# A change to a kernel

A Trainium2 kernel in raw Bass. Each change is traced through the code before it is run; then its result is given, and at the end why.

## The inputs

From the reference program:

~~~python
D_MODEL = 1024
BATCH = 1
SEQ = 128
DEPTH = 2
DEC_BATCH = 1
DEC_SEQ = 512
PAST_LEN = 128
GRID_W = 64
N_DIR = 2
N_ADA = 6
RMS_EPS = 1e-6
N_A_LAYERS = (DEPTH + 1) // 2
N_B_LAYERS = DEPTH // 2
A_HEADS = 8
A_DK = D_MODEL // 16
A_DV = D_MODEL // A_HEADS
A_CHUNK = 64
A_QK = A_HEADS * A_DK
A_V = A_HEADS * A_DV
A_COLS = 2 * A_QK + 2 * A_V + 2 * N_DIR * A_HEADS
B_HEAD_DIM = 64
B_HEADS = D_MODEL // B_HEAD_DIM
B_LORA_W = 64
B_LORA_A = 64
B_LORA_G = 128
B_DECAY_SCALE = 0.606531
B_LN_EPS = 64e-5
D_FF = 128 * ((8 * D_MODEL // 3 + 127) // 128)
N_EXPERTS = 8
TOP_K = 2
D_FF_EXPERT = D_FF // 2
kernel_name = 'bidir_mlstm_rwkv7_prefix_diffusion_step'
~~~

The reference program's inputs, by name, type and shape:

~~~text
x_prompt: float32 [1, 128, 1024]
x_sample: float32 [1, 512, 1024]
state_mlstm_C: float32 [1, 1, 2, 8, 64, 128]
state_mlstm_n: float32 [1, 1, 2, 8, 64]
state_mlstm_m: float32 [1, 1, 2, 8]
state_rwkv_S: float32 [1, 1, 2, 16, 64, 64]
c: float32 [1, 1024]
c_ctx: float32 [1024]
w_ada: float32 [2, 1024, 6144]
b_ada: float32 [2, 6144]
g_norm1: float32 [2, 1024]
g_norm2: float32 [2, 1024]
w_m_in: float32 [1, 1024, 3104]
b_m_in: float32 [1, 3104]
g_m_head: float32 [1, 1024]
w_m_out: float32 [1, 1024, 1024]
mu_rwkv: float32 [1, 6, 1024]
w_rkv: float32 [1, 3, 1024, 1024]
w_decay0: float32 [1, 2, 1024]
w_decay1: float32 [1, 2, 1024, 64]
w_decay2: float32 [1, 2, 64, 1024]
w_iclr0: float32 [1, 2, 1024]
w_iclr1: float32 [1, 2, 1024, 64]
w_iclr2: float32 [1, 2, 64, 1024]
w_gate1: float32 [1, 1024, 128]
w_gate2: float32 [1, 128, 1024]
k_k: float32 [1, 1024]
k_a: float32 [1, 1024]
r_k: float32 [1, 16, 64]
g_ln_x: float32 [1, 1024]
b_ln_x: float32 [1, 1024]
w_rwkv_out: float32 [1, 1024, 1024]
w_ff_gu: float32 [1, 1024, 5632]
w_ff_down: float32 [1, 2816, 1024]
w_router: float32 [1, 1024, 8]
b_router: float32 [1, 8]
w_exp_gu: float32 [1, 8, 1024, 2816]
w_exp_down: float32 [1, 8, 1408, 1024]
g_final: float32 [1024]
~~~

## The kernel

This version passes the check below. Parts that the changes do not touch are left out, as marked.

~~~python
from contextlib import ExitStack
import numpy as np
import concourse.bass as bass
from concourse import mybir
F32 = mybir.dt.float32
ALU = mybir.AluOpType
ACT = mybir.ActivationFunctionType
AX = mybir.AxisListType
P = 128
D = 1024
KT = D // P
LAT, CTX = 512, 128
# ... lines 13 to 16 left out
AH, DK, DV = 8, 64, 128
CH = TOK // P
BH, HD = 16, 64
# ... lines 20 to 28 left out
RING = 3
# ... lines 30 to 38 left out
for _name, _w in (("in_scale", IN_TILES), ("eps", 1), ("ln_eps", 1), ("kk_back", 1), ("ident", 128), ("ones", 128), ("headones", 128), ("headmean", 128), ("center", 128),
                  ("neg0", 128), ("neg1", 128), ("strict0", 128), ("within", 4 * HD), ("off", 6 * HD), ("eye64", HD),
# ... lines 41 to 45 left out
VEC = {}
# ... lines 47 to 53 left out
class Steps:
    def __init__(self, sem, names):
        self.sem, self.names, self.at = sem, names, {n: k + 1 for k, n in enumerate(names)}
        assert len(self.at) == len(names)
        self.next = 0
    def done(self, ins, name):
        assert self.names[self.next] == name, (self.names[self.next], name)
        self.next = (self.next + 1) % len(self.names)
        ins.then_inc(self.sem, 1)
    def wait(self, eng, name, lap=0):
        eng.wait_ge(self.sem, lap * len(self.names) + self.at[name])
# ... lines 65 to 76 left out
def mlstm_steps():
# ... lines 78 to 83 left out
    for n, (c, kind) in enumerate(VK):
# ... lines 85 to 124 left out
LEVELS = (4, 8, 16, 32, 64)
OFF = {2: 0, 4: 1, 8: 2, 16: 3, 32: 4, 64: 5}
UNITS = 2 * C64
PAIRS = (((0, 2, 4, 6), (1, 3, 5, 7)), ((10, 12, 14, 16), (11, 13, 15, 17)), ((8, 18), (9, 19)))
PIECES = [(k, i) for i in range(3) for k in ("GK", "GB")] + [("V", 0)] + [(k, i) for i in range(3) for k in ("KB", "Q", "MV")]
BYACT = ("V", "KB", "Q", "MV")
PREP = {"pe": ["w0", "a0", "w1", "a1", "knorm", "gate", "bonus"],
        "act": ["thw0", "tha0", "sqk", "thw1", "tha1", "knln", "knorm", "e10", "e20", "pend0", "e11", "e21", "pend1", "gate"],
        "dve": ["c0", "f0", "kd0", "kmax", "kk", "b0", "R0", "Q0", "K0", "B0", "c1", "f1", "kd1", "b1", "R1", "Q1", "K1", "B1", "kds", "rk", "rkk", "yb"]}
# ... lines 134 to 140 stand in the diff
        "dve": [n for i in range(3) for n in (f"PT{i}", f"RW{i}")]}
RUN = {"f": [(t, t + 1) for t in range(7)], "b": [(17 - t, 16 - t) for t in range(7)], "cf": [(8, 9), (9, None)], "cb": [(19, 18), (18, None)]}
ROWS = [("f", "b", 0), ("cf", "cb", 0), ("f", "b", 1), ("f", "b", 2), ("cf", "cb", 1)] + [("f", "b", t) for t in range(3, 7)]
CHAIN = {"pe": ["in0"] + [n for k, (fa, bd, t) in enumerate(ROWS) for n in ([f"{fa}{t}", f"{bd}{t}"] if k != 1 else []) + (["cf0", "cb0"] if k == 0 else []) + ([f"in{k + 1}"] if 0 < k < 8 else [])] + ["y"], "act": [f"{fa}{t}" for fa, bd, t in ROWS],
         "dve": [f"{bd}{t}" for fa, bd, t in ROWS]}
LAST = {"pe": ["yc", "var"], "act": ["sq", "ln", "std"], "dve": ["y", "yn", "yg"]}
HT = TOK // 2
# ... lines 148 to 161 left out
def build(nc, A):
    with ExitStack() as ctx:
# ... lines 164 to 180 left out
        PS = ctx.enter_context(nc.psum_tensor("PS", [P, 8, 512], F32))
        psf = PS[:].rearrange("p b n -> p (b n)")
        def cst(name, rows=slice(0, P)):
            a, w = CONST[name]
            return const[rows, a:a + w]
# ... lines 186 to 190 left out
        class Region:
            def __init__(self):
                self.at = 0
            def __call__(self, *shape):
                n = int(np.prod(shape))
                v = arena[:, self.at:self.at + n]
                self.at += n
                assert self.at <= NA, self.at
# ... lines 199 to 214 left out
        vaug_at = r.at
# ... lines 216 to 219 left out
        r.at = vaug_at + ADA_SLOTS * KT * 256 + 2 * 256
# ... lines 221 to 255 left out
        def late_tile(group, q, kt):
            at = late_at[group][q] + kt * 256
            if group == 10 and q == 3 and kt >= SPLIT_KT:
                at = split_at + (kt - SPLIT_KT) * 256
            return arena[:, at:at + 256]
# ... lines 261 to 264 left out
        sums_at = r.at
# ... lines 266 to 273 left out
        r.at = sums_at
# ... lines 275 to 282 left out
        kbt_at = r.at
        KBt = r(UNITS, 2, HD)
        la_at = r.at
        LA = r(UNITS, 2, HD)
        LTm = r(3, UNITS, HD)
        XX = r(UNITS, 2, HD)
        BY = r(UNITS, HD)
# ... lines 290 to 292 left out
        split = r.at
# ... lines 294 to 306 left out
        y_in = lambda j: T7 if j + 1 < KT else T0
        y_normed = lambda j: T6 if j + 1 < KT else T1
        WU = XX
        PT = BY
        first_banks = {"a0": 0, "w1": 2, "a1": 4, "gate": 2}
        prep_out = lambda j, which: psf[:, 512 * first_banks.get(which, 6):][:, 0:TOK] if j == 0 else psf[:, 3072:3072 + TOK]
        chunk_of = lambda u: u % C64
        Barb = lambda hs, u: arena[hs, kbt_at + u * 128 + HD:kbt_at + u * 128 + HD + 2 * (la_at - kbt_at)].rearrange("p (a n) -> p a n", a=2)[:, :, 0:HD]
# ... lines 315 to 320 stand in the diff
            return a[:, 10 * i:10 * i + 8].rearrange("p (k r) n -> p r k n", r=2)
        def bank_pair(b, i, w):
            n = len(PAIRS[i][0])
            return PS[:, b:b + 2, 0:n * w].rearrange("p r (k m) -> p r k m", k=n)
        def eyes(i):
            return cst("eye64").unsqueeze(1).unsqueeze(1).to_broadcast([P, 2, len(PAIRS[i][0]), HD])
        merged = lambda a: a.rearrange("p u a n -> p u (a n)")
        r = Region()
# ... lines 329 to 333 left out
        assert r.at <= split, (r.at, split)
        rkv_t = blocks(arena[:, r.at:], 3)
        assert r.at + 3 * KT // 2 * HT <= split + 3 * TOK
# ... lines 337 to 346 left out
        routed = r.at
# ... lines 348 to 350 left out
        r.at = routed
# ... lines 352 to 402 left out
        masks = Steps(sem("masks"), MASKS)
        inv_pe, inv_act, inv_dve = (Steps(sem(f"inv_{e}"), INV[e]) for e in ("pe", "act", "dve"))
# ... lines 405 to 435 left out
        base, after = {}, []
# ... lines 437 to 455 left out
        LO, HI = slice(0, HT), slice(HT, TOK)
        def seven_bank(k, name, first=0):
            b = (first + 7 * k + SEVEN.index(name)) % 6
# ... lines 459 to 461 left out
        def ffd_bank(p, name):
            return PS[:, (FF_LAST + 7 * p + PRODUCTS.index(name)) % 6, 0:HT]
        def tile_done(eng, name, t):
            eng.wait_ge(tiles_done, t + (base[name] + 1))
        def stream(sp, dram, first, count, width):
            n0 = slab_n["sp"]
            def load(k, slot):
                src = dram[k + first] if isinstance(k, int) else dram[bass.ds(k + first, 1)].rearrange("a p n -> p (a n)")
                sp.dma_start(ring[:, slot, 0:width], src).then_inc(slab_ready[slot], 16)
# ... lines 471 to 489 left out
        def slabs(pe, count, body):
            n0 = slab_n["pe"]
            def one(k, u, lap):
                slot = (n0 + u) % RING
                pe.wait_ge(slab_ready[slot], lap * 16 + 16 * ((n0 + u) // RING + 1))
                body(k, u, slot)
# ... lines 496 to 524 left out
        def _(sp):
# ... lines 526 to 626 left out
            with sp.Fori(0, NE) as e:
                n0 = slab_n["sp"]
                per = 15
                for k in range(per):
                    slot = (n0 + k) % RING
# ... lines 632 to 638 left out
                    sp.dma_start(ring[:, slot, 0:w], src).then_inc(slab_ready[slot], 16)
# ... lines 640 to 644 left out
        def _(pool):
            pool.wait_ge(loaded, 32)
            mpool.done(pool.memset(glow[0:64], 1.0), "ones")
            for d in range(2):
                rows = slice(32 * d, 32 * d + 32)
                heads = cst("ident")[rows, 32 * d:32 * d + AH].unsqueeze(2).to_broadcast([32, AH, 64])
# ... lines 651 to 713 left out
            for j in range(KT):
                off = lambda lv, n: cst("off")[:, OFF[lv] * HD:(OFF[lv] + 1) * HD].unsqueeze(1).to_broadcast([P, n, HD])
                off2 = cst("off")[:, 0:HD].unsqueeze(1).unsqueeze(1)
                if j:
                    inv_pe.wait(pool, "Y162", j - 1)
                    chain_pe.wait(pool, "y", j - 1)
                for i in range(3):
                    gram_dve.wait(pool, f"GB{i}", j)
                    masks.done(pool.tensor_tensor(of_pair(LTm[:, 0], i), of_pair(LA[:, :, 0], i), off2.to_broadcast([P, 2, len(PAIRS[i][0]), HD]), ALU.mult), f"off2{i}")
                    masks.wait(pool, f"off2{i}", j)
                    masks.done(pool.tensor_tensor(of_pair(XX[:, :, 1], i), eyes(i), of_pair(LTm[:, 0], i), ALU.subtract), f"xt{i}")
                for lv in LEVELS:
                    if lv == 16:
                        masks.wait(pool, "xt2", j)
                    if lv >= 16:
                        inv_pe.wait(pool, f"Y{lv // 8}2", j)
                    elif j:
                        inv_pe.wait(pool, f"Y{lv * 8}2", j - 1)
# ... lines 732 to 749 left out
        def _(pe):
# ... lines 751 to 825 left out
            def tokens_wait(name, steps, lap=0):
                if name in ("P5", "P4", "P6", "P7"):
                    steps.wait(pe, {"P5": "T1", "P4": "T4", "P6": "T2", "P7": "T3"}[name], lap)
            def normed(n, name, first):
                at = {"P1": 0, "P2": 4}.get(name)
                if not first or at is None:
                    return None
                return lambda i: normed_wait(pe, n, at + i)
# ... lines 834 to 893 left out
            def scores(u):
                n, hf = u // 2, u % 2
                tok = slice(MGRP[n][1] * P, (MGRP[n][1] + 1) * P)
                for i in range(4):
                    pr, pair = slice(64 * (i % 2), 64 * (i % 2) + 64), 2 * hf + i // 2
# ... lines 899 to 911 left out
            for u in range(NU):
# ... lines 913 to 915 left out
                tok = slice(c * P, (c + 1) * P)
# ... lines 917 to 926 left out
                for i in range(4):
                    pr, pair = slice(64 * (i % 2), 64 * (i % 2) + 64), 2 * hf + i // 2
# ... lines 929 to 950 left out
            for k, n in enumerate(SECOND):
# ... lines 952 to 982 left out
            part_of = lambda i: next(g for g, (a, b) in enumerate(FFD_PARTS) if a <= i < b)
            def ffd_bank_free(p, name):
                i = 7 * p + PRODUCTS.index(name) - 6
# ... lines 986 to 1029 left out
            def lora(k, u, slot):
                w = ring[:, slot, 0:KT * 256].rearrange("p (kt n) -> p kt n", kt=KT)
# ... lines 1032 to 1042 left out
            eye_of = lambda hs: cst("eye64", hs)
# ... lines 1044 to 1049 left out
            def lora_mm(j, which):
                d, kind = int(which[1]), "wa".index(which[0])
                dd = slice(64 * d, 64 * d + 64)
                if which == "w0":
                    pe.wait_ge(l2_in, 16 * j + 16)
                    if j:
                        inv_act.wait(pe, "M2", j - 1)
# ... lines 1057 to 1078 left out
            def piece(j, n):
# ... lines 1080 to 1092 left out
                if kind == "V":
                    for k in range(5):
                        for r in range(2):
                            c = 2 * k + r
                            for h, hs in enumerate(heads):
                                m = pe.matmul(PS[token(c, h), b + r, k * HD:(k + 1) * HD], rkv[j % 2][hs, 2, c * HD:(c + 1) * HD], eye_of(hs), start=True, stop=True)
                if kind == "KB":
                    for k in range(len(PAIRS[i][0])):
                        for w in range(2):
                            for r in range(2):
                                u = PAIRS[i][r][k]
                                for h, hs in enumerate(heads):
                                    m = pe.matmul(PS[token(u, h), b + r, (2 * k + w) * HD:(2 * k + w + 1) * HD], KBf[hs, u, w], eye_of(hs), start=True, stop=True)
                if kind in ("GK", "GB"):
                    prep_dve.wait(pe, "B1" if i else "B0", j)
                    for k in range(len(PAIRS[i][0])):
                        for r in range(2):
                            u = PAIRS[i][r][k]
                            for h, hs in enumerate(heads):
                                m = pe.matmul(PS[token(u, h), b + r, k * P:(k + 1) * P], KBf[hs, u, 0 if kind == "GK" else 1],
                                              QR[hs, u, 0:2 + j % 2:1 + j % 2], start=True, stop=True)
                if kind == "Q":
                    for k in range(len(PAIRS[i][0])):
                        for r in range(2):
                            u = PAIRS[i][r][k]
                            for hs in heads:
                                m = pe.matmul(PS[hs, b + r, k * HD:(k + 1) * HD], QR[hs, u, 0], eye_of(hs), start=True, stop=True)
                if kind == "MV":
                    gram_dve.wait(pe, f"GK{i}", j)
                    gram_act.wait(pe, "V0", j)
                    for k in range(len(PAIRS[i][0])):
                        for r in range(2):
                            u = PAIRS[i][r][k]
                            for h, hs in enumerate(heads):
                                m = pe.matmul(PS[hs, b + r, k * HD:(k + 1) * HD], MA[token(u, h), u, 0], Vt[token(u, h), chunk_of(u)], start=True, stop=True)
                gram_pe.done(m, f"{kind}{i}")
            def first_inverse(j, i):
# ... lines 1130 to 1150 stand in the diff
                    inv_act.wait(pe, f"M{i}", j)
# ... lines 1152 to 1179 stand in the diff
                for k in range(len(PAIRS[i][0])):
                    for r in range(2):
                        u = PAIRS[i][r][k]
                        for h, hs in enumerate(heads):
                            m = pe.matmul(PS[token(u, h), 2 * i + r, k * P:(k + 1) * P], XX[hs, u, 1], QM[hs, u].rearrange("p a n -> p (a n)"), start=True, stop=True)
                post_pe.done(m, f"WU{i}")
            def transition(j, i):
# ... lines 1187 to 1192 left out
                for k in range(len(PAIRS[i][0])):
                    for r in range(2):
                        u = PAIRS[i][r][k]
                        for h, hs in enumerate(heads):
                            m = pe.matmul(PS[hs, b + r, k * P:(k + 1) * P], WU[token(u, h), u, 0], Barb(token(u, h), u), start=True, stop=True)
                post_pe.done(m, f"PR{i}")
            def y_at(hs, u):
                c = u % C64
                return PS[hs, 4 + c % 2, (c // 2) * HD:(c // 2 + 1) * HD]
            def y_inputs(j):
                masks.wait(pe, "Ark", j)
                for c in range(C64):
                    for h, hs in enumerate(heads):
                        pe.matmul(y_at(hs, c), Vt[token(c, h), c], MA[token(c, h), c, 1], start=c < 2, stop=False)
                for u in range(UNITS):
                    for h, hs in enumerate(heads):
                        m = pe.matmul(y_at(hs, u), WU[token(u, h), u, 1], LA[token(u, h), u, 1], start=False, stop=False)
                post_pe.done(m, "end")
            def state_inputs(j, n):
                fa, bd, t = ROWS[n]
                for run in ((fa, bd) if RUN[fa][t][0] % 2 or n == 1 else (bd, fa)):
# ... lines 1214 to 1217 left out
                    for h, hs in enumerate(heads):
                        pe.matmul(PS[hs, 2 + q, 0:HD], KBt[token(u, h), u, 0], Vt[token(u, h), chunk_of(u)], start=True, stop=False)
                    for h, hs in enumerate(heads):
                        m = pe.matmul(PS[hs, 2 + q, 0:HD], KBt[token(u, h), u, 1], WU[token(u, h), u, 1], start=False, stop=first)
# ... lines 1222 to 1225 left out
            def chain_step(j, n):
                fa, bd, t = ROWS[n]
                chain_pe.wait(pe, f"in{n}", j)
                for q, run in enumerate((fa, bd)):
# ... lines 1230 to 1232 left out
                    for hs in heads:
                        m = pe.matmul(PS[hs, 2 + q, 0:HD], PT[hs, u], St[hs, u], start=False, stop=True)
                    chain_pe.done(m, f"{run}{t}")
            def y_state(u):
                for hs in heads:
                    m = pe.matmul(y_at(hs, u), St[hs, u], QR[hs, u, 1 + par], start=False, stop=u in (10, 7))
# ... lines 1239 to 1244 left out
                piece(0, n)
                if n == 9:
                    bonus(0)
            for j in range(KT):
                nxt = j + 1 < KT
                par = j % 2
                gram_dve.wait(pe, "GB2", j)
# ... lines 1252 to 1259 stand in the diff
                    for i in range(3):
                        correction(j, lv, i)
                    if nxt and lv < 16:
                        lora_mm(j + 1, {4: "a0", 8: "a1"}[lv])
                    for i in range(3):
                        double(j, lv, i)
                    if nxt and lv == 4:
# ... lines 1267 to 1282 left out
                for n, (fa, bd, t) in enumerate(ROWS):
# ... lines 1284 to 1334 left out
            for c in range(CH):
                m = pe.transpose(PS[:, 2, c * NE:(c + 1) * NE], logit_rows[0:NE, c * P:(c + 1) * P], cst("ident", slice(0, NE))[:, 0:NE])
# ... lines 1337 to 1364 left out
            with pe.If(dense):
                pe.wait_ge(hnt_ready, 2 * CH)
                pe.wait_ge(comb_ready, 1)
                for e in range(NE):
                    pe.wait_ge(free["cb"], e + 1)
                    for c in range(CH):
                        m = pe.matmul(acc(e % 3)[:, c * P:(c + 1) * P], comb_w[:, c, e:e + 1].to_broadcast([P, P]), cst("ident"),
# ... lines 1372 to 1374 left out
                with pe.Fori(0, NE) as e:
                    for k in range(15):
                        slot = (n0 + k) % RING
                        pe.wait_ge(slab_ready[slot], e * 80 + 16 * ((n0 + k) // RING + 1))
                        if k < ET:
                            w = ring[:, slot, 0:KT * 256].rearrange("p (kt n) -> p kt n", kt=KT)
                        else:
                            w = ring[:, slot, :].rearrange("p (kt n) -> p kt n", kt=ET)
# ... lines 1383 to 1409 left out
            with pe.Else():
                def products(e):
                    for k in range(15):
                        slot = (n0 + k) % RING
                        pe.wait_ge(slab_ready[slot], e * 80 + 16 * ((n0 + k) // RING + 1))
                        if k < ET:
                            w = ring[:, slot, 0:KT * 256].rearrange("p (kt n) -> p kt n", kt=KT)
# ... lines 1417 to 1424 left out
                        else:
                            w = ring[:, slot, :].rearrange("p (kt n) -> p kt n", kt=ET)
# ... lines 1427 to 1450 left out
                with pe.Fori(1, NE) as e:
                    pe.wait_ge(xg_in, e * 32 + 32)
                    for i in range(4):
                        if i == 2:
                            pe.wait_ge(yo_dve, e * 2 + 2)
                        for t in range(2):
                            b0 = t * 256
                            kts = slice((2 * i + t) * P, (2 * i + t + 1) * P)
                            pe.transpose(PS[:, (1, 2, 6, 7)[i], b0:b0 + P], xg[:, 0, kts], cst("ident"))
                            m = pe.transpose(PS[:, (1, 2, 6, 7)[i], b0 + P:b0 + CAP], xg[0:CAP - P, 1, kts],
                                             cst("ident", slice(0, CAP - P))[:, 0:CAP - P])
# ... lines 1462 to 1482 left out
        def _(act):
            def norm_a(n, buf, done=None, at=0):
                for kt in range(KT):
                    if done:
                        act.wait_ge(done, at + kt + 1)
# ... lines 1488 to 1499 left out
            def copy_rows(group, bank):
# ... lines 1501 to 1503 left out
                act.activation(ada_rows[:, group % 2], PS[:, bank, 0:256], ACT.Copy).then_inc(ada_copied, 1)
            copy_rows(0, 0)
            copy_rows(1, 1)
            def copy_late(group):
                act.wait_ge(ada_used, group + 1)
                act.activation(late_rows[group], late_bank[group], ACT.Copy).then_inc(ada_copied, 1)
            def norm_b(n, buf, layer, which):
                for kt in range(KT):
                    act.wait_ge(norm_x, 8 * n + kt + 1)
                    for s, (lo, hi) in enumerate(HALVES[0:1] if kt in BY_VECTOR[n] else HALVES):
# ... lines 1514 to 1518 left out
            R = slice(0, 64)
# ... lines 1520 to 1540 left out
            def finish_in(k):
                for n in (2 * k, 2 * k + 1):
                    in_dve.wait(act, "C22" if n % 2 else "C12", k)
                    if n < 18:
                        act.activation(z[:, n], z[:, n], ACT.Copy, scale=DK ** -0.5).then_inc(in_fin, 1)
# ... lines 1546 to 1562 left out
            for n, (c, kind) in enumerate(VK):
                if kind != "k":
                    mpe.wait(act, f"T{n}")
                    dst = vaug[:, c, 4 * int(kind[1]):4 * int(kind[1]) + 4, 0:DV]
                    mact.done(act.activation(dst, PS[:, n % 4, :].rearrange("p (h n) -> p h n", h=4), ACT.Copy), f"T{n}")
            finish_in(IN_SLABS - 1)
            def square_rows(n):
                c = MGRP[n][1]
                mpool.wait(act, f"add{2 * n + 1}")
                if n != SECOND[0]:
                    mdve.wait(act, f"ms{SECOND[SECOND.index(n) - 1]}")
# ... lines 1574 to 1592 left out
            def residual_laps(n, buf, pe_steps, act_steps, dve_steps, u, tiles):
                for k in range(4):
# ... lines 1595 to 1597 left out
                    act_steps.done(act.activation(u[0], seven_bank(k, "P1"), ACT.Copy), "c1")
# ... lines 1599 to 1609 left out
            halves = (slice(0, HT), slice(HT, TOK))
            for k in range(FT):
# ... lines 1612 to 1614 left out
                ffg_act.done(act.activation(ff_u[0], seven_bank(k, "P1"), ACT.Copy), "c1")
                for n, after_c in enumerate(("C11", "C12")):
# ... lines 1617 to 1619 left out
            for p in range(4):
# ... lines 1621 to 1623 left out
                ffd_act.done(act.activation(c1d, ffd_bank(p, "P1"), ACT.Copy), "c1")
# ... lines 1625 to 1630 left out
            for n in (1, 2, 5, 3):
                on, an = neg[n]
                act.activation(on, an, ACT.Copy, scale=-1.0).then_inc(xx_act, 1)
            act.wait_ge(zero_stored, 64)
            def store_pair(k):
                for m, name in enumerate(("C12", "C22")):
                    slot = 2 * (k % 2) + m
                    rk_dve.wait(act, name, k)
                    act.dma_start(A["rkv_s"][2 * (k % 4) + m, :, k // 4, :], stage[:, slot]).then_inc(stored[slot], 16)
            for k in range(12):
# ... lines 1641 to 1643 left out
                rk_act.done(act.activation(rkv_u[0], seven_bank(k, "P1"), ACT.Copy), "c1")
# ... lines 1645 to 1648 left out
            for t, fn in enumerate((ACT.Tanh, ACT.Copy, ACT.Sigmoid)):
# ... lines 1650 to 1672 left out
            def chunk_ends(j, d):
                prep_act.wait(act, f"e1{d}", j)
                k = 0 if d else 63
                prep_act.done(act.activation(pend[:, j % 2, d * C64:(d + 1) * C64].unsqueeze(2),
                                             T5.rearrange("p (c n) -> p c n", c=C64)[:, :, k:k + 1], ACT.Copy), f"pend{d}")
            def gate(j):
                prep_pe.wait(act, "gate", j)
                prep_dve.wait(act, "b1", j)
                prep_act.done(act.activation(gk[:, j], prep_out(j, "gate"), ACT.Copy), "gate")
            def piece(j, n):
# ... lines 1683 to 1691 left out
                elif kind == "KB":
                    dst, src = of_pair(merged(KBt), i), bank_pair(b, i, P)
                else:
                    dst, src = of_pair(QM[:, :, int(kind == "MV")], i), bank_pair(b, i, HD)
                gram_act.done(act.activation(dst, src, ACT.Copy), f"{kind}{i}")
            def sides(j):
                for i in range(3):
                    n = len(PAIRS[i][0])
                    inv_pe.wait(act, f"M{i}", j)
                    inv_act.done(act.activation(of_pair(XX[:, :, 1], i)[:, 1], PS[:, 6 + i % 2, 0:n * HD].rearrange("p (k m) -> p k m", k=n), ACT.Copy), f"M{i}")
            def doubled(j, lv):
# ... lines 1703 to 1709 stand in the diff
                run, bd, t = ROWS[n]
                u, to = RUN[run][t]
                chain_pe.wait(act, f"{run}{t}", j)
                chain_act.done(act.activation(So[:, 0] if to is None else St[:, to], PS[:, 2, 0:HD], ACT.Copy, scale=pend[:, j % 2, u:u + 1]), f"{run}{t}")
            rates(0, 0)
            key_square(0)
            rates(0, 1)
# ... lines 1717 to 1724 left out
            for j in range(KT):
# ... lines 1726 to 1747 left out
                for i in range(3):
                    post_pe.wait(act, f"WU{i}", j)
                    post_act.done(act.activation(of_pair(merged(WU), i), bank_pair(2 * i, i, P), ACT.Copy, scale=-1.0), f"WU{i}")
# ... lines 1751 to 1753 left out
                for n, (fa, bd, t) in enumerate(ROWS):
# ... lines 1755 to 1772 left out
            for n in range(2 * CH):
                act.wait_ge(hnt_t, n + 1)
                act.activation(hnt[:, n // 2, (n % 2) * 512:(n % 2) * 512 + 512], PS[:, 3 + n % 5, :], ACT.Copy).then_inc(hnt_ready, 1)
# ... lines 1776 to 1779 left out
            with act.If(dense):
                credit(act, free["cb"], 3)
                for e in range(NE):
                    act.wait_ge(cb_full, e + 1)
                    act.activation(cb[:, e], acc(e % 3), ACT.Copy).then_inc(free["cb"], 1)
# ... lines 1785 to 1789 left out
            with act.Else():
# ... lines 1791 to 1800 left out
                def expert(e, last):
                    for i in (0, 2):
                        act.wait_ge(xg_t, e * 4 + (i + 1))
                        src = PS[:, (1, 2, 6, 7)[i], :].rearrange("p (t n) -> p t n", t=2)[:, :, 0:CAP]
                        act.activation(xe[:, 2 * i:2 * i + 2], src, ACT.Copy).then_inc(xe_act, 1)
# ... lines 1806 to 1812 left out
                    for o in range(4):
                        tile_done(act, "moe", e * 30 + (2 * ET + 2 * o))
                        act.activation(yf[:, 2 * o], PS[:, 4, 0:CAP], ACT.Copy).then_inc(yf_act, 1)
                    for half in range(2):
# ... lines 1817 to 1819 left out
                        act.activation(yo[:, 0, half * 512:half * 512 + 512], PS[:, 4 + half, :], ACT.Copy).then_inc(yo_act, 1)
# ... lines 1821 to 1828 left out
                def first_row(c):
                    act.wait_ge(gathered[c], 32)
                    act.activation(hnt[:, c], hnt[:, c], ACT.Copy, scale=p1[:, c:c + 1]).then_inc(weighted, 1)
# ... lines 1832 to 1848 left out
        def _(dve):
# ... lines 1850 to 1877 left out
            link(dve.tensor_tensor(db_in[:].unsqueeze(2), b_pairs[:, :, 1:2], b_pairs[:, :, 0:1], ALU.subtract))
            for kt in range(1, KT - 2):
                add_square(0, hn, kt)
            def sums_ahead(n, k, pe_steps, sums):
# ... lines 1882 to 1887 left out
                sums.done(dve.tensor_tensor(a21, a11, a21, ALU.subtract), "S3")
                sums.done(dve.tensor_tensor(fourth_sum(n), a12, a11, ALU.add), "S4a")
                sums.wait(dve, "S4a", k)
                sums.done(dve.tensor_tensor(fourth_sum(n), fourth_sum(n), first_sum(n), ALU.subtract), "S4")
            def second_sum(n, k, pe_steps, sums):
# ... lines 1893 to 1895 left out
                sums.done(dve.tensor_tensor(a11, first_sum(n), a11, ALU.subtract), "S2")
            def token_sums(src, tok, steps, lap, first_k, pe_steps):
# ... lines 1898 to 1900 left out
                steps.done(dve.tensor_tensor(tok[0], b12, b11, ALU.subtract), "T1")
                steps.wait(dve, "T1", lap)
                steps.done(dve.tensor_tensor(tok[1], b22, tok[0], ALU.subtract), "T2")
                steps.wait(dve, "T2", lap)
                steps.done(dve.tensor_tensor(tok[2], b21, tok[1], ALU.subtract), "T4")
                steps.done(dve.tensor_tensor(b12, b22, b12, ALU.subtract), "T3")
# ... lines 1907 to 2158 left out
            mdve.done(dve.tensor_tensor(rows_of_heads(9), rows_of_heads(9), ms[:, MGRP[9][1]].unsqueeze(2).to_broadcast([P, AH, DV]), ALU.mult), "hn9")
            dve.sem_inc(mods_ready, 1)
            dve.wait_ge(og_ready, 8)
            for k, n in enumerate(SECOND):
# ... lines 2163 to 2171 left out
            def ffd_sums(p):
# ... lines 2173 to 2181 left out
                fds.done(dve.tensor_tensor(S2d, S1d, w1[:, 0], ALU.subtract), "S2")
                fds.done(dve.tensor_tensor(w2[:, 0], w1[:, 0], w2[:, 0], ALU.subtract), "S3")
                fds.wait(dve, "S2", p)
                fds.done(dve.tensor_tensor(S4d, w1[:, 1], S2d, ALU.subtract), "S4")
# ... lines 2186 to 2189 left out
            for k in range(FT):
# ... lines 2191 to 2199 left out
                for n, part in enumerate((LO, HI)):
# ... lines 2201 to 2208 left out
            for g, (a, b) in enumerate(FFD_PARTS):
                b11, b12, b21, b22 = (hid_pair[:, a:b, n // 2, (LO, HI)[n % 2]] for n in range(4))
                fdt.done(dve.tensor_tensor(T1d[:, a:b], b12, b11, ALU.subtract), f"T1{g}")
                fdt.wait(dve, f"T1{g}")
                fdt.done(dve.tensor_tensor(T2d[:, a:b], b22, T1d[:, a:b], ALU.subtract), f"T2{g}")
                fdt.wait(dve, f"T2{g}")
                fdt.done(dve.tensor_tensor(T4d[:, a:b], b21, T2d[:, a:b], ALU.subtract), f"T4{g}")
                fdt.done(dve.tensor_tensor(b12, b22, b12, ALU.subtract), f"T3{g}")
            bank = lambda name: ffd_bank(p, name)
            for p in range(4):
                done = lambda name, i: ffd_dve.done(i, name)
                self_wait = lambda name, lap=p: ffd_dve.wait(dve, name, lap)
# ... lines 2221 to 2255 left out
            def shift(pair):
                normed_wait(dve, 2, 3 if pair < 2 else KT - 1)
                for n in ((0, 4), (1,), (2, 5), (3,))[pair]:
                    (o, a, b), (on, an) = sub[n], neg[n]
                    dve.tensor_tensor(o, a, b, ALU.subtract).then_inc(xx_ready, 1)
# ... lines 2261 to 2276 left out
            for k in range(12):
                slot = 2 * (k % 2)
                second_sum(RK0 + k, k, rk_pe, rk_sums)
                if k > 1:
                    dve.wait_ge(stored[slot], 16 * (k // 2))
                    dve.wait_ge(stored[slot + 1], 16 * (k // 2))
                first_column(k, stage[:, slot], rkv_u, rk_pe, rk_act, rk_dve)
# ... lines 2284 to 2289 left out
                other_blocks(k, stage[:, slot], stage[:, slot + 1], rkv_u, rk_pe, rk_dve)
# ... lines 2291 to 2299 left out
            half = lambda d: slice(d * C64, (d + 1) * C64)
            def log_decay(j, d):
# ... lines 2302 to 2307 left out
                rev = slice(None, None, -1) if d else slice(None)
# ... lines 2309 to 2323 left out
            def features(j, d):
# ... lines 2325 to 2334 left out
                to, frm, edge = (slice(0, HD - 1), slice(1, HD), slice(HD - 1, HD)) if d else (slice(1, HD), slice(0, HD - 1), slice(0, 1))
# ... lines 2336 to 2352 left out
            def piece(j, n):
# ... lines 2354 to 2359 left out
                src, dst = bank_pair(piece_bank(n), i, P), of_pair(merged(MA if kind == "GK" else LA), i)
                if i == 2:
                    m = within.unsqueeze(1).to_broadcast([P, 2, 2, P])
                else:
                    m = within[:, i:i + 1].unsqueeze(1).to_broadcast([P, 2, 4, P])
                gram_dve.done(dve.tensor_tensor(dst, src, m, ALU.mult), f"{kind}{i}")
            def carry(j, n):
                fa, run, t = ROWS[n]
                u, to = RUN[run][t]
                chain_pe.wait(dve, f"{run}{t}", j)
                chain_dve.done(dve.tensor_scalar(So[:, 1] if to is None else St[:, to], PS[:, 3, 0:HD], pend[:, j % 2, u:u + 1], None, ALU.mult), f"{run}{t}")
            def corrected(j, lv):
                for i in range(3):
# ... lines 2373 to 2379 stand in the diff
            features(0, 0)
            log_decay(0, 1)
            rate(0, 1)
            features(0, 1)
            for n in range(len(PIECES)):
                piece(0, n)
            bonus_keys(0)
            bonus(0)
            for j in range(KT):
# ... lines 2389 to 2407 left out
                for i in range(3):
                    post_pe.wait(dve, f"PR{i}", j)
                    src = bank_pair((6, 0, 6)[i], i, P)
                    rr = of_pair(QR[:, :, 1 + j % 2], i)
                    post_dve.done(dve.tensor_tensor(of_pair(PT, i), eyes(i), src[:, :, :, 0:HD], ALU.add), f"PT{i}")
# ... lines 2413 to 2418 left out
                for n, (fa, bd, t) in enumerate(ROWS):
# ... lines 2420 to 2441 left out
            cd = cst("code").unsqueeze(1).to_broadcast([P, CH, NE])
# ... lines 2443 to 2445 left out
            link(dve.tensor_tensor(lg, PS[:, 2, 0:CH * NE].rearrange("p (c e) -> p c e", c=CH),
                                   br.unsqueeze(1).to_broadcast([P, CH, NE]), ALU.add))
            wide_ = lambda a: a.unsqueeze(2).to_broadcast([P, CH, NE])
            def top(src, mx, oh):
                link(dve.tensor_reduce(mx, src, AX.X, ALU.max))
                link(dve.tensor_tensor(eq, src, wide_(mx), ALU.is_equal))
                link(dve.tensor_tensor(eq, eq, cd, ALU.mult))
                link(dve.tensor_reduce(e12, eq, AX.X, ALU.max))
# ... lines 2454 to 2460 left out
            link(dve.tensor_tensor(e12, mx2, mx1, ALU.subtract))
# ... lines 2462 to 2465 left out
            for k, oh in enumerate((oh1, oh2)):
                link(dve.tensor_tensor(eq, oh, row_of, ALU.mult))
                link(dve.tensor_reduce(rows_f[:, k], eq, AX.X, ALU.add))
            link(dve.tensor_reduce(over, PS[:, 1, 0:NE], AX.X, ALU.max))
# ... lines 2470 to 2514 left out
            with dve.Else():
# ... lines 2516 to 2534 left out
                def scaled(c):
                    cols = slice(c * P, (c + 1) * P)
# ... lines 2537 to 2546 left out
                def added(c):
                    cols, s = slice(c * P, (c + 1) * P), int(c * P >= LAT)
# ... lines 2549 to 2572 left out
def constants():
# ... lines 2574 to 2578 left out
    eye = (p == f)
    put("ident", eye)
# ... lines 2581 to 2586 left out
    put("center", eye - same / HD)
# ... lines 2588 to 2591 left out
    put("eye64", s_ == t_)
# ... lines 2593 to 2608 left out
def layout(i):
# ... lines 2610 to 2638 left out
    S = a["state_rwkv_S"][0, 0].reshape(2, KT, 2, HD, HD)
# ... lines 2640 to 2642 left out
    def put(name, val):
        at, w = VEC[name]
# ... lines 2645 to 2652 left out
    at = VEC["m0"][0]
# ... lines 2654 to 2663 left out
    S = r["S_out"].reshape(KT, 2, HD, 2, HD).transpose(3, 0, 1, 4, 2)
# ... lines 2665 to 2667 left out
def declare(nc, arrays):
    A = {n: nc.dram_tensor(f"in_{n}", a.shape, F32, kind="ExternalInput").ap() for n, a in arrays.items()}
    A.update({n: nc.dram_tensor(n, s, F32, kind="ExternalOutput").ap() for n, s in OUTS.items()})
    A["rows"] = nc.dram_tensor("expert_rows", (NE * CAP, D), F32, kind="Internal").ap()
# ... lines 2672 to 2681 left out
~~~

## The check

Each version is built for the chip and then run in the instruction-level simulator with its race detector on. The run must end, and the outputs must be finite and agree with the reference within bounds. A version can fail by a data race, a semaphore race, a deadlock, NaN or inf, wrong values, a read of memory that it has not written, or a refusal by the build. The simulator fills memory that was never written with NaN and refuses most reads of bytes that still belong to an earlier tile.

## Change 1, to the kernel above

~~~diff
--- before.py
+++ after.py
@@ -134,7 +134,7 @@
 GRAM = {"pe": [f"{k}{i}" for k, i in PIECES], "act": [f"{k}{i}" for k, i in PIECES if k in BYACT],
         "dve": [f"{k}{i}" for k, i in PIECES if k not in BYACT]}
 MASKS = [n for i in range(3) for n in (f"off2{i}", f"xt{i}")] + ["off4", "off8", "Ark", "off16", "off32", "off64"]
-INV = {"pe": [f"{ph}{i}" for ph in ("Y2", "M") for i in range(3)] + [n for lv in LEVELS for n in [f"Y{lv}{i}" for i in range(3)] + [f"{ph}{lv}{i}" for i in range(3) for ph in ("XZ" if lv < 64 else "Z")]],
+INV = {"pe": [f"{ph}{i}" for i in range(3) for ph in ("Y2", "M")] + [n for lv in LEVELS for n in [f"Y{lv}{i}" for i in range(3)] + [f"{ph}{lv}{i}" for i in range(3) for ph in ("XZ" if lv < 64 else "Z")]],
        "act": [f"M{i}" for i in range(3)] + [f"Z{lv}{i}" for lv in LEVELS for i in range(3)],
        "dve": [f"Y{lv}{i}" for lv in (2,) + LEVELS for i in range(3)]}
 POST = {"pe": [f"WU{i}" for i in range(3)] + [f"PR{i}" for i in range(3)] + ["end"], "act": [f"WU{i}" for i in range(3)],
@@ -315,6 +315,19 @@
         heads = (slice(0, HD), slice(HD, P))
         token = lambda u, h: heads[h ^ (u % 2)]
         piece_bank = lambda n: 6 * (n % 2)
+        turns_side = lambda i, k: int(k >= len(PAIRS[i][0]) // 2)
+        def inverse_at(i, k, h, lap):
+            return heads[h ^ (turns_side(i, k) & lap % 2)]
+        def by_turns(i):
+            n = len(PAIRS[i][0])
+            return [(k, r) for m in range(n // 2) for r in range(2) for k in (m, m + n // 2)]
+        def halves_of(i, lap):
+            n = len(PAIRS[i][0])
+            return [(slice(0, n // 2), False), (slice(n // 2, n), True)] if lap % 2 else [(slice(0, n), False)]
+        def turned_units(a, i):
+            if i == 2:
+                return a.rearrange("p (d c) n -> p d c n", d=2)[:, :, 8:10]
+            return a[:, 10 * i:10 * i + 8].rearrange("p (t s) n -> p t s n", t=2)
         def of_pair(a, i):
             if i == 2:
                 return a.rearrange("p (d c) n -> p d c n", d=2)[:, :, 8:10].rearrange("p k r n -> p r k n")
@@ -1130,21 +1143,21 @@
                 masks.wait(pe, f"off2{i}", j)
                 if j and i:
                     (last_act.wait(pe, "ln", j - 1) if i == 1 else last_dve.wait(pe, "yn", j - 1))
+                masks.wait(pe, f"xt{i}", j)
+                if i == 2:
+                    inv_act.wait(pe, "M0", j)
                 for k in range(len(PAIRS[i][0])):
                     for r in range(2):
                         u = PAIRS[i][r][k]
                         for h in range(2):
                             ts = token(u, h)
                             m = pe.matmul(PS[ts, 2 * i + r, k * HD:(k + 1) * HD], LTm[ts, 0, u], eye_of(ts), start=True, stop=True)
+                        if r == 0:
+                            v = PAIRS[i][1][k]
+                            for h, hs in enumerate(heads):
+                                moved = pe.matmul(PS[hs, 6 + i % 2, k * HD:(k + 1) * HD], eye_of(token(v, h)), XX[token(v, h), v, 1], start=True, stop=True)
                 inv_pe.done(m, f"Y2{i}")
-            def change_sides(j, i):
-                masks.wait(pe, f"xt{i}", j)
-                if i == 2:
-                    inv_act.wait(pe, "M0", j)
-                for k, u in enumerate(PAIRS[i][1]):
-                    for h, hs in enumerate(heads):
-                        m = pe.matmul(PS[hs, 6 + i % 2, k * HD:(k + 1) * HD], eye_of(token(u, h)), XX[token(u, h), u, 1], start=True, stop=True)
-                inv_pe.done(m, f"M{i}")
+                inv_pe.done(moved, f"M{i}")
             def correction(j, lv, i):
                 if lv == 4:
                     inv_dve.wait(pe, f"Y2{i}", j)
@@ -1152,28 +1165,38 @@
                 else:
                     inv_act.wait(pe, f"Z{lv // 2}{i}", j)
                 masks.wait(pe, f"off{lv}", j)
+                lap = LEVELS.index(lv)
                 for k in range(len(PAIRS[i][0])):
                     for r in range(2):
                         u = PAIRS[i][r][k]
-                        for h, hs in enumerate(heads):
-                            m = pe.matmul(PS[hs, 2 * i + r, k * HD:(k + 1) * HD], LTm[token(u, h), OFF[lv] % 3, u], XX[token(u, h), u, 0], start=True, stop=True)
+                        b = 2 * i + (r ^ (turns_side(i, k) & lap % 2))
+                        for h in range(2):
+                            m = pe.matmul(PS[inverse_at(i, k, h, lap), b, k * HD:(k + 1) * HD], LTm[token(u, h), OFF[lv] % 3, u], XX[token(u, h), u, 0], start=True, stop=True)
                 inv_pe.done(m, f"Y{lv}{i}")
             def double(j, lv, i):
                 inv_dve.wait(pe, f"Y{lv}{i}", j)
-                if lv < 64:
-                    for k in range(len(PAIRS[i][0])):
-                        for r in range(2):
+                lap, n = LEVELS.index(lv), len(PAIRS[i][0])
+                if lv == 64:
+                    for r in range(2):
+                        for k in range(n):
                             u = PAIRS[i][r][k]
-                            for h, hs in enumerate(heads):
-                                m = pe.matmul(PS[token(u, h), 2 * i + r, k * P:k * P + HD], XX[hs, u, 1], BY[hs, u], start=True, stop=True)
-                    inv_pe.done(m, f"X{lv}{i}")
-                for r in range(2):
-                    if r and lv < 64:
-                        inv_pe.wait(pe, f"X{lv}{i}", j)
-                    for k in range(len(PAIRS[i][0])):
+                            for hs in heads:
+                                m = pe.matmul(PS[hs, 2 * i + r, k * P + HD:(k + 1) * P], BY[hs, u], XX[hs, u, 1], start=True, stop=True)
+                    inv_pe.done(m, f"Z{lv}{i}")
+                    return
+                for k in range(n):
+                    for r in range(2):
                         u = PAIRS[i][r][k]
-                        for hs in heads:
-                            m = pe.matmul(PS[hs, 2 * i + r, k * P + HD:(k + 1) * P], BY[hs, u], XX[hs, u, 1], start=True, stop=True)
+                        b = 2 * i + (r ^ (turns_side(i, k) & lap % 2))
+                        for h in range(2):
+                            at = inverse_at(i, k, h, lap)
+                            m = pe.matmul(PS[token(u, h), b, k * HD:(k + 1) * HD], XX[at, u, 1], BY[at, u], start=True, stop=True)
+                inv_pe.done(m, f"X{lv}{i}")
+                for k, r in by_turns(i):
+                    u, slot = PAIRS[i][r][k], 2 * (k % (n // 2)) + r
+                    for h in range(2):
+                        at = inverse_at(i, k, h, lap)
+                        m = pe.matmul(PS[inverse_at(i, k, h, lap + 1), 2 * i + turns_side(i, k), 256 + slot * HD:256 + (slot + 1) * HD], BY[at, u], XX[at, u, 1], start=True, stop=True)
                 inv_pe.done(m, f"Z{lv}{i}")
             def solve(j, i):
                 inv_act.wait(pe, f"Z64{i}", j)
@@ -1252,8 +1275,6 @@
                 gram_act.wait(pe, "MV2", j)
                 for i in range(3):
                     first_inverse(j, i)
-                for i in range(3):
-                    change_sides(j, i)
                 if nxt:
                     lora_mm(j + 1, "w0")
                 for lv in LEVELS:
@@ -1703,7 +1724,10 @@
                 for i in range(3):
                     inv_pe.wait(act, f"Z{lv}{i}", j)
                     if lv < 64:
-                        inv_act.done(act.activation(of_pair(merged(XX), i), bank_pair(2 * i, i, P), ACT.Copy), f"Z{lv}{i}")
+                        for ks, swapped in halves_of(i, LEVELS.index(lv)):
+                            act.activation(of_pair(XX[:, :, 0], i)[:, ::-1 if swapped else 1, ks], bank_pair(2 * i, i, HD)[:, :, ks], ACT.Copy)
+                        n = len(PAIRS[i][0]) * HD
+                        inv_act.done(act.activation(turned_units(XX[:, :, 1], i), PS[:, 2 * i:2 * i + 2, 256:256 + n].rearrange("p t (s m) -> p t s m", m=HD), ACT.Copy), f"Z{lv}{i}")
                     else:
                         inv_act.done(act.activation(of_pair(XX[:, :, 1], i), bank_pair(2 * i, i, P)[:, :, :, HD:P], ACT.Copy), f"Z{lv}{i}")
             def carry(j, n):
@@ -2373,7 +2397,10 @@
                     inv_pe.wait(dve, f"Y{lv}{i}", j)
                     if lv == 2 and i == 0 and j:
                         chain_pe.wait(dve, "y", j - 1)
-                    inv_dve.done(dve.tensor_tensor(of_pair(XX[:, :, 0] if lv == 2 else BY, i), eyes(i), bank_pair(2 * i, i, HD), ALU.subtract), f"Y{lv}{i}")
+                    for ks, swapped in halves_of(i, LEVELS.index(lv) if lv > 2 else 0):
+                        eye = cst("eye64").unsqueeze(1).unsqueeze(1).to_broadcast([P, 2, ks.stop - ks.start, HD])
+                        m = dve.tensor_tensor(of_pair(XX[:, :, 0] if lv == 2 else BY, i)[:, ::-1 if swapped else 1, ks], eye, bank_pair(2 * i, i, HD)[:, :, ks], ALU.subtract)
+                    inv_dve.done(m, f"Y{lv}{i}")
             log_decay(0, 0)
             rate(0, 0)
             key_max(0)
~~~

### Trace

Step 1. The hunks in order.
- `INV["pe"]`: the first six names become Y20, M0, Y21, M1, Y22, M2 (before: Y20, Y21, Y22, M0, M1, M2). This renumbers the values on semaphore inv_pe.
- Helpers: `turns_side`, `inverse_at`, `by_turns`, `halves_of`, `turned_units`.
- `first_inverse`: takes in the body of `change_sides`, with identity matmuls into banks 6 + i%2 between the Y2 matmuls into banks 2i and 2i+1. Both increments stand at the end.
- `correction` and `double`: bank and partition half now depend on lap and k. The X-before-Z wait goes. Z moves to columns 256 and up.
- The loop calling `change_sides` is removed.
- ACT `doubled`: one or two copies for XX[...,0], then one for XX[...,1].
- DVE `corrected`: one or two subtractions, the last one incrementing.

Step 2. Renumbering. `done` asserts the name against the list, and the calls run Y2{i} then M{i} for i = 0, 1, 2, so every assert holds. Values within a lap j: Y20=1, M0=2, Y21=3, M1=4, Y22=5, M2=6. The list has the same length, so later values stand. A name check covers the Python call order only; which instruction carries which increment is a separate question, left for step 7.

Step 3. Do the new banks keep row tiles apart? The Trainium skill's PSUM page says TensorE writes from different row tiles into one bank and quadrant may not overlap. Let s be `turns_side` and `token` be half h^r.
- Correction: row half h^r, column half h^(s·lap), bank 2i + (r^(s·lap)). Row equals column exactly in bank 2i.
- X: row half h^(s·lap), column half h^r, the same bank, so the same rule.
- Z, lap 0 to 3: row h^(s·lap), column h^(s·(lap+1)), bank 2i+s. For s=0 they are equal, in bank 2i; for s=1 exactly one of lap and lap+1 is odd, so they differ, in bank 2i+1.

Every quadrant of each bank is fed from one row half, so dropping the X wait is sound. At lv=64, Z has row equal to column in both banks, but it starts after `inv_dve.wait(pe, f"Y{lv}{i}", j)`, and DVE signals that only after Y64. The two families do not overlap.

Step 4. Do X and Z land where ACT reads them? X uses columns k*64, at most 255; Z uses 256 + slot*64. For i=0, k=3, r=1: unit 7, side 1, slot 2*(3%2)+1 = 3. `turned_units` gives t=1, s=3, unit 4+3 = 7. For i=2, k=1, r=0: unit 18, side 1, slot 0; the d=1, c=8 entry is unit 18. The widths are n=256 for four pairs and n=128 for two. On an odd lap the second half of k sits in the opposite bank, and `[:, ::-1 if swapped else 1, ks]` reverses the destination's r to match, in ACT and in DVE alike. The views have the partition plus three free dims. They agree.

Step 5. Partition halves across laps. M leaves XX[...,1] on half h for lap 0. Z writes at `inverse_at(..., lap + 1)`, ACT copies straight down, and the next lap reads at that lap's `inverse_at`. Lap 3 (lv=32) hands over at lap 4, which is even, so half h returns for lv=64, where the code reads `hs`. BY follows Y's rows within one lap. The data flow is right in value.

Step 6. Earlier use of banks 6 and 7, and a possible cycle. M0 now writes bank 6 before Y21 is issued. The last piece in those banks is MV2 (n=15, `piece_bank` 6), and `gram_act.wait(pe, "MV2", j)` stands before the loop. Bank 6 is reused at i=2 behind `inv_act.wait(pe, "M0", j)`; M0 is signalled by PE in the i=0 call and copied by `sides`. Pool's xt{i} follows off2{i} with no new PE wait between. ACT's code just ahead of `sides` is left out, but the printed lines give no cycle.

Step 7. Which instructions carry inv_pe's first two increments? For i=0 the pairs are k = 0..3. At k=0 the order is: r=0, two Y2 matmuls for unit 0 into bank 0; then, under `if r == 0:`, two moves of unit 1 into bank 6, setting `moved`; then r=1, two Y2 matmuls for unit 1 into bank 1, setting `m`. k=1 and k=2 repeat it. At k=3:
- r=0: Y2 of unit 6, h=0 and 1, into bank 0;
- moves of unit 7 into bank 6, the second being the final `moved`;
- r=1: Y2 of unit 7 into bank 1, columns 192 to 255, the second being the final `m`.

So `moved` is two matmuls ahead of `m` in the PE queue. The calls are `inv_pe.done(m, f"Y2{i}")` and then `inv_pe.done(moved, f"M{i}")`, but each attaches `then_inc(self.sem, 1)` to its own instruction. The TensorE page states that matmuls start and complete in program order. The first increment to arrive is therefore the one on `moved`: value 1, the number of Y20. Value 2, the number of M0, arrives with `m`. The labels are crossed against the queue.

Step 8. Who relies on value 1? DVE in `corrected`: `inv_pe.wait(dve, f"Y{lv}{i}", j)` with lv=2, i=0, j=0 is `wait_ge(sem, 1)`. It then subtracts `bank_pair(2 * i, i, HD)`, which is banks 0 and 1, columns 0 to 255, all 128 partitions. At value 1 the two matmuls of unit 7 into bank 1, columns 192 to 255, need not have completed. Could another wait cover them? The only one between is `chain_pe.wait(dve, "y", j - 1)` under `and j`; it is absent at j=0 and concerns the previous j otherwise. Later PE increments are not awaited before the subtraction. The read is unordered with those writes.

Step 9. The other trips. For i=1, value 3 comes from `moved` after unit 16's Y2, while unit 17's Y2 into bank 3 is still due. For i=2, value 5 comes after unit 18's Y2, while unit 19's into bank 5 is due. The same gap opens for every i and every j. ACT's wait for M{i} errs to the safe side, since `m` follows `moved`. `correction` at lv=4 waits on inv_dve Y2{i}, and through it inherits the early read.

Step 10. Is this a semaphore race instead? Both increments come from PE matmuls in a fixed order, so value 1 is always met by `moved`; no two increments compete for it. The fault is in the memory access: a DVE read of PSUM against a TensorE write of the same bytes, and of the same bank and quadrants.

Step 11. The split ACT and DVE instructions increment only on the last. The PSUM page calls both queues strict FIFO, the halves write disjoint units, and nothing there is met before step 8.

Step 12. Weighing. The layout, banks and lap turns are consistent. The missing order exists on every schedule, because Y2{i}'s number is reached by a matmul issued before the last Y2 matmuls. The subtraction may read finished values in practice, as only two small matmuls remain, so wrong values or NaN are less certain than the race detector's report. The forecast is a data race on PSUM bank 1 between PE's Y2 matmuls of unit 7 and DVE's first subtraction, at j=0.

Verdict before the run: it fails with a data race (chance of passing: 6 in 100).

### Result

The version failed with a data race.

~~~text
PsumBankConflict: PSUM bank conflict (core 0): DVE READ(PS) and the earlier PE WRITE(PS) both use PSUM bank 1, partitions 0-31, and nothing orders them: the earlier instruction is PE instruction #2941 and engine DVE is only synchronized with PE instructions through #2939.
Prior Instruction I-4847 :  PE Matmult out=[dt.float32@PS_set+704:[[4096, 64], [1, 64]]] in=[dt.float32@const_set+1693:[[3047, 64], [1, 64]], dt.float32@arena_set+14528:[[34560, 64], [1, 64]]] start_tensor_calc=True stop_tensor_calc=True tile_size=(64, 64) tile_position=(0, 0)  update:S[inv_pe]++1
Current Instruction I-21640 : DVE TensorTensor wait:S[inv_pe]>=1 out=[dt.float32@arena_set+17920:[[34560, 128], [128, 2], [256, 4], [1, 64]]] in=[dt.float32@const_set+1693:[[3047, 128], [0, 2], [0, 4], [1, 64]], dt.float32@PS_set:[[4096, 128], [512, 2], [1, 256]]] op=AluOpType.subtract  update:S[inv_dve]++1
~~~

## Trying a fix

Steps 7 and 8 found this: PE #2941 is unit 7's last Y2 matmul (`PS_set+704`, bank 1), #2939 is `moved`, and DVE waits `S[inv_pe]>=1`. Names must follow queue order, M before Y2; this also mends Pool's `Y22` wait and keeps the interleaving.

~~~diff
--- before.py
+++ after.py
@@ -135,5 +135,5 @@
         "dve": [f"{k}{i}" for k, i in PIECES if k not in BYACT]}
 MASKS = [n for i in range(3) for n in (f"off2{i}", f"xt{i}")] + ["off4", "off8", "Ark", "off16", "off32", "off64"]
-INV = {"pe": [f"{ph}{i}" for i in range(3) for ph in ("Y2", "M")] + [n for lv in LEVELS for n in [f"Y{lv}{i}" for i in range(3)] + [f"{ph}{lv}{i}" for i in range(3) for ph in ("XZ" if lv < 64 else "Z")]],
+INV = {"pe": [f"{ph}{i}" for i in range(3) for ph in ("M", "Y2")] + [n for lv in LEVELS for n in [f"Y{lv}{i}" for i in range(3)] + [f"{ph}{lv}{i}" for i in range(3) for ph in ("XZ" if lv < 64 else "Z")]],
        "act": [f"M{i}" for i in range(3)] + [f"Z{lv}{i}" for lv in LEVELS for i in range(3)],
        "dve": [f"Y{lv}{i}" for lv in (2,) + LEVELS for i in range(3)]}
@@ -1157,6 +1157,6 @@
                             for h, hs in enumerate(heads):
                                 moved = pe.matmul(PS[hs, 6 + i % 2, k * HD:(k + 1) * HD], eye_of(token(v, h)), XX[token(v, h), v, 1], start=True, stop=True)
+                inv_pe.done(moved, f"M{i}")
                 inv_pe.done(m, f"Y2{i}")
-                inv_pe.done(moved, f"M{i}")
             def correction(j, lv, i):
                 if lv == 4:
~~~

M0 becomes value 1, carried by `moved` after every move of i=0, and Y20 becomes value 2, carried by the last Y2 matmul. DVE then waits for all of banks 0 and 1. ACT may copy earlier, but every move it needs precedes its increment. The list length and later values stand. The remaining risk is a second fault in the turned banks or the reversed views, which the first stop hid; steps 3 to 5 support those. Chance of passing: 88 in 100.

The patched version passed the check.

The pass confirms, in the simulator, that Y2{i}'s number now stands for its last matmul; the patched version was not run on a chip. The patch cures the fault and gives up nothing of the interleaving, nor does it add a wait. Pool's `Y22` wait is mended by the same renumbering, though no message reported it. No run tested either hunk alone, but by `assert self.names[self.next] == name` one without the other stops the build.

## Why change 1 failed

The rule that decides the case is the TensorE page's completion order, taken together with the code's numbering: a counted value belongs to whichever matmul reaches it first in the queue, and the assert in `done` checks only the order of the calls. Before the change, Y2 was signalled before `change_sides` issued its moves.

On a chip the fault is exposed too (not run): the PSUM page gives `PSUM_COLLISION` and wrong reads for TensorE writing and VectorE reading one bank and quadrant at once.

The trace in hindsight. Step 7 decided it, by placing `moved` two matmuls ahead of `m`. Step 8 named the very pair: DVE's first subtraction against unit 7's Y2 in bank 1, columns 192 to 255.

Step 6 left ACT's code ahead of `sides` unseen. The pass of the patched version settles, for the simulator, its doubt about a cycle, and it supports the bank, side and view checks of steps 3 to 5, since those lines are unchanged there. The same gap for i=1 and i=2 in step 9 was not reported, as the run stopped at the first conflict; the patched version has it for no i. Step 8 followed DVE's wait; Pool's wait for `Y22` before the `off16` mask rested on the same crossed numbers.

To carry over. When two interleaved PE matmul groups signal one counted semaphore, compare the queue position of the matmul that carries each increment with the numbers in the step list. An assert on the order of the `done` calls does not check that.
